# A change to a kernel

A Trainium2 kernel in raw Bass. Each change is traced through the code before it is run; then its result is given, and at the end why.

## The inputs

From the reference program:

~~~python
D_MODEL = 1024
BATCH = 1
SEQ = 256
DEPTH = 2
N_MIXERS = 2
D_FF = 2816
HG_HEADS = 8
HG_KEY = D_MODEL // HG_HEADS
HG_VAL = D_MODEL // HG_HEADS
HG_CHUNK = 64
FOX_HEADS = 16
FOX_HEAD_DIM = D_MODEL // FOX_HEADS
Q_BLOCK = 128
N_HG_LAYERS = (DEPTH + 1) // 2
N_FOX_LAYERS = DEPTH // 2
EPS = 1e-6
MASK_VALUE = -1e30
MIN_GATE = 1e-30
DEPTH_2 = 1
CHUNK = 64
SB_HEADS = 8
SB_HEAD_DIM = 64
SB_WIDTH = SB_HEADS * SB_HEAD_DIM
DA_HEADS = 4
DA_HEAD_DIM = 64
DA_V_DIM = 2 * DA_HEAD_DIM
DA_QK_WIDTH = DA_HEADS * 2 * DA_HEAD_DIM
DA_V_WIDTH = DA_HEADS * DA_V_DIM
N_SUB = 3
NEG = -1e30
IN_SIZES = (SB_WIDTH, SB_WIDTH, SB_WIDTH, DA_QK_WIDTH, DA_QK_WIDTH, DA_V_WIDTH, D_MODEL, D_MODEL)
IN_WIDTH = sum(IN_SIZES)
IN_SPLITS = tuple(int(v) for v in np.cumsum(IN_SIZES)[:-1])
_drawn_inputs = setup_inputs
def setup_inputs(seed=0):
    out = dict(first_inputs(seed))
    for name, value in second_inputs(seed + 1).items():
        if name != "x":
            out[name + "_2"] = value
    return out
def setup_inputs(seed=0):
    import zlib
    import numpy as np
    out = dict(_drawn_inputs(seed))
    spreads = {}
    factors = {'fox_q_norm_g': 7.245,
     'fox_k_norm_g': 8.0,
     'b_ada_2': 4.715,
     'da_lambda_q1_2': 40.574,
     'da_lambda_k1_2': 64.0,
     'da_lambda_q2_2': 2.96,
     'da_subln_2': 12.908}
    for name, (base, spread) in spreads.items():
        noise = np.random.default_rng([zlib.crc32(name.encode()), seed]).standard_normal(out[name].shape)
        drawn = base * np.exp(spread * noise) if base else spread * noise
        out[name] = __import__('jax').numpy.asarray(drawn.astype(out[name].dtype))
    for name, factor in factors.items():
        out[name] = (out[name] * factor).astype(out[name].dtype)
    return out
~~~

## The kernel

This version passes the check below. Parts that the changes do not touch are left out, as marked.

~~~python
import math
from contextlib import ExitStack
import numpy as np
import concourse.bass as bass
import concourse.mybir as mybir
from concourse.alu_op_type import AluOpType as ALU
F32 = mybir.dt.float32
F32R = mybir.dt.float32r
U8 = mybir.dt.uint8
ACT = mybir.ActivationFunctionType
AX_X = mybir.AxisListType.X
P = 128
T = 256
TILES = T // P
D = 1024
KD = D // P
F = 2816
FC = 256
NF = F // FC
COLS = 512
HALF = D // COLS
SLOT = 4 * COLS
SLOTS = 4
EPS = 1e-6
HG_H = 8
FOX_H, FOX_D = 16, 64
SB_H, SB_D = 8, 64
DA_H, DA_D, DA_V = 4, 64, 128
CHUNK = 64
LAMBDA_INIT = 0.8 - 0.6 * math.exp(-0.3 * 0)
# ... lines 31 to 40 left out
UP_BANK, HT_BANK, SMALL_BANK = 4, 6, 7
CONSTS = ("ident", "ones", "cum", "neg_suffix", "neg_ones", "before", "before_add", "no_mask", "causal_add")
LEVELS = (0, 64, 32, 16, 8, 4, 2, 1)
def shape_tables():
# ... lines 45 to 52 left out
    levels = []
# ... lines 54 to 56 left out
    levels = np.concatenate(levels, axis=1).astype(np.float32)
# ... lines 58 to 60 left out
        for first, n, at in ((0, P, 0), (P, T, P)):
# ... lines 62 to 65 left out
    def __init__(self, kind, chunks, filled, seen, name, turned=None, norm=None):
        self.kind, self.chunks, self.filled = kind, chunks, tuple(filled)
        self.ffn, self.kept = seen["ffn"], seen["kept"]
        self.result = seen["result"]
        self.name, self.turned, self.norm = name, turned, norm
def plan():
    filled, stages = [0] * SLOTS, []
    seen = {"ffn": 0, "kept": 0, "result": 0}
    def add(kind, chunks, **more):
# ... lines 75 to 102 left out
        self.engine, self.sem, self.n = engine, sem, 0
# ... lines 104 to 113 left out
def build(nc, a, out):
# ... lines 115 to 117 left out
    with ctx:
        def sb(name, shape, dtype=F32):
            return ctx.enter_context(nc.sbuf_tensor(name, shape, dtype))
        def sem(name):
            return ctx.enter_context(nc.semaphore(name))
# ... lines 123 to 125 left out
        raw = sb("raw", [P, SLOTS, SLOT])
        w_hi = sb("w_hi", [P, SLOTS, SLOT], F32R)
        w_lo = sb("w_lo", [P, SLOTS, SLOT], F32R)
        gate = sb("gate", [P, TILES, FC])
        hidden = sb("hidden", [P, TILES, FC])
        hT_hi = sb("hT_hi", [P, 2, T], F32R)
# ... lines 132 to 138 stand in the diff
        mod_gate = sb("mod_gate", [P, 3, KD])
        c_silu = sb("c_silu", [P, KD])
        lb = sb("lb", [P, 6, HG_H])
        small = sb("small", [P, 512])
# ... lines 143 to 149 stand in the diff
        ident = C["ident"]
        ROWS_A = 116
# ... lines 152 to 157 left out
        n_ss, n_std, n_rstd = small[:, 0:4], small[:, 4:8], small[:, 8:12]
        eps_col = small[:, 12:13]
# ... lines 160 to 166 stand in the diff
                                        for i in range(4))
        d_ss, d_std, d_rstd = (small[:, 464 + 8 * i:472 + 8 * i] for i in range(3))
        def region(at, *shape):
            n = math.prod(shape)
            r = arena[:, at:at + n]
# ... lines 172 to 183 left out
        hg_p = region(0, TILES, 4 * D)
        hg_g0, hg_g1 = region(0, 2048), region(4096, 2048)
        hg_qT, hg_kT, hg_b = region(8192, 2048), region(10240, 2048), region(12288, 2048)
# ... lines 187 to 199 stand in the diff
        tm_r = [0, 1536, 5120, 6656]
# ... lines 201 to 204 left out
        split_used = [sem(f"split_used{s}") for s in range(SLOTS)]
        x_loaded = [sem("x_loaded0"), sem("x_loaded1")]
        ident_loaded, rows_loaded, consts_loaded = sem("ident_loaded"), sem("rows_loaded"), sem("consts_loaded")
        levels_loaded = sem("levels_loaded")
        small_loaded = sem("small_loaded")
        cols_turned, cols_ready = sem("cols_turned"), sem("cols_ready")
        c_ready, eps_ready, lb_exp = sem("c_ready"), sem("eps_ready"), sem("lb_exp")
        lam_sum, lam_exp, lam_one, lam_wide, lam_ready = (sem(n) for n in (
            "lam_sum", "lam_exp", "lam_one", "lam_wide", "lam_ready"))
        zf_loaded, zf_rounded, zf_split = sem("zf_loaded"), sem("zf_rounded"), sem("zf_split")
        lb_diff, levels_ready = sem("lb_diff"), sem("levels_ready")
# ... lines 216 to 219 left out
        actT_hi_ready, actT_ready = sem("actT_hi_ready"), sem("actT_ready")
# ... lines 221 to 227 stand in the diff
        gates0_done = sem("gates0_done")
# ... lines 229 to 236 left out
            "hg_f", "hg_ln", "hg_kT_ready", "hg_b_ready", "hg_zeroed"))
# ... lines 238 to 245 stand in the diff
            "fx_scored", "fx_max", "fx_exp", "fx_pT", "fx_pT_act", "fx_pT_dve", "fx_pv", "fx_gate", "fx_o"))
# ... lines 247 to 269 left out
        def acc(half, t):
            return ps[:, HALF * t + half, :]
# ... lines 272 to 274 left out
        def result_done(engine, st, t):
            if t == 0:
                engine.wait_ge(result0_done, st.result + 1)
            else:
                engine.wait_ge(split_used[3], st.filled[3] + (2 if st.kind == "ffn" else 1))
# ... lines 280 to 288 left out
        def _(sp):
# ... lines 290 to 292 left out
            def up_weights(st, c):
                w_gate, w_up, _ = ffn_w[st.ffn]
                for half, (s, n) in enumerate((first_slot(st, c), (1, st.filled[1] + c))):
# ... lines 296 to 299 left out
                    nc.sync.dma_start(to[:, :, FC:COLS], w_up[:, ks, bass.ds(c * FC, FC)]).then_inc(raw_loaded[s], 16)
            def down_weights(st, c, s, fills):
                free(s, st.filled[s] + fills)
                rows = ffn_w[st.ffn][2].rearrange("(c k p) n -> p c k n", p=P, k=2)[:, bass.ds(c, 1), :, :]
                to = raw[:, s:s + 1, :].rearrange("p c (k n) -> p c k n", k=2)
                for k in range(2):
                    nc.sync.dma_start(to[:, :, k, :], rows[:, :, k, :]).then_inc(raw_loaded[s], 16)
            def proj_pair(st, i):
                for s in range(SLOTS):
# ... lines 309 to 311 left out
                    for part in range(2):
                        ks = slice(k + 2 * part, k + 2 * part + 2)
                        nc.sync.dma_start(to[:, 2 * part:2 * part + 2, :],
                                          proj_w[st.name][:, ks, bass.ds(c * COLS, COLS)]).then_inc(raw_loaded[s], 16)
# ... lines 316 to 348 left out
        @block.gpsimd
# ... lines 350 to 357 stand in the diff
                    .then_inc(lo_ready[s], 1)
# ... lines 359 to 364 stand in the diff
            pool.wait_ge(hg_kT_ready, 1)
            for n, h in enumerate(LEVELS[1:] + (P,)):
# ... lines 367 to 375 left out
            def ada_unit(piece, i, s):
# ... lines 377 to 383 left out
                nc.gpsimd.tensor_tensor(r[:, 0:4, :], r[:, 0:4, :], r[:, 4:8, :], ALU.add).then_inc(ada_by4, 1)
                pool.wait_ge(ada_by4, n + 1)
                nc.gpsimd.tensor_tensor(r[:, 0:2, :], r[:, 0:2, :], r[:, 2:4, :], ALU.add).then_inc(ada_by2, 1)
# ... lines 387 to 409 left out
        def _(pe):
            def three(to, hi, lo, whi, wlo, start, stop):
                nc.tensor.matmul(to, hi, whi, start=start, stop=False, skip_group_check=True)
                nc.tensor.matmul(to, hi, wlo, start=False, stop=False, skip_group_check=True)
                return nc.tensor.matmul(to, lo, whi, start=False, stop=stop, skip_group_check=True)
# ... lines 415 to 425 left out
            def tile_product(st, to, b, t, between=None):
                tok = slice(t * P, (t + 1) * P)
                for k in range(KD):
# ... lines 429 to 436 left out
                    if k % 4 == 3 and t == TILES - 1:
                        last.then_inc(split_used[s], 1)
# ... lines 439 to 450 left out
            def ffn(st):
                filled, n = st.filled, st.ffn * NF
                def up(c, s):
                    if s == 0 and positive(2 * (n + c)):
                        pe.wait_ge(hidden_ready, 2 * (n + c))
                    slot, fills = (1, filled[1] + c) if s else first_slot(st, c)
                    pe.wait_ge(lo_ready[slot], fills + 1)
                    for t in range(TILES):
                        for kk in range(4):
                            k = 4 * s + kk
                            w = slice(kk * COLS, (kk + 1) * COLS)
                            tok = slice(t * P, (t + 1) * P)
                            last = three(ps[:, UP_BANK + t, :], actT_hi[:, k, tok], actT_lo[:, k, tok],
                                         w_hi[:, slot, w], w_lo[:, slot, w], k == 0, k == KD - 1)
# ... lines 465 to 490 stand in the diff
                first_chunk(st, [ps[:, UP_BANK + t, :] for t in range(TILES)], up0_done)
# ... lines 492 to 494 left out
                turn_hidden(0)
                up(1, 1)
                down(0, True)
                with pe.Fori(2, NF - 1) as c:
                    up(c, 0)
                    turn_hidden(c - 1)
                    up(c, 1)
                    down(c - 1, False)
                up(NF - 1, 0)
# ... lines 504 to 519 stand in the diff
                filled = st.filled
                def chunk(i, b):
# ... lines 522 to 524 left out
                    for s in (2 * b, 2 * b + 1):
                        pe.wait_ge(lo_ready[s], filled[s] + i + 1)
                        for t in range(TILES):
                            tok = slice(t * P, (t + 1) * P)
# ... lines 529 to 535 left out
                        last.then_inc(split_used[s], 1)
# ... lines 537 to 543 left out
            def gate_part(st, b, half, t, to):
                s, n = 2 * b + half, st.chunks // 2
                tok = slice(t * P, (t + 1) * P)
# ... lines 547 to 551 left out
                if t == TILES - 1:
                    last.then_inc(split_used[s], 1)
# ... lines 554 to 559 left out
            def out_proj(st, src):
                turn_tile(st, src, 0)
                tile_product(st, acc(0, 0), 0, 0, lambda: turn_tile(st, src, 1))
                tile_product(st, acc(1, 0), 1, 0).then_inc(result0_done, 1)
# ... lines 564 to 580 left out
                    last = nc.tensor.matmul(ps[:, HT_BANK + k // 4, (k % 4) * P:(k % 4 + 1) * P], C["ones"],
                                            gate_diag[:, k, :], start=True, stop=True)
                last.then_inc(gate_wide, 1)
            def hgrn(st):
# ... lines 585 to 626 left out
                pe.wait_ge(hg_masked, len(LEVELS) + 1)
# ... lines 628 to 635 left out
            def fox(st):
# ... lines 637 to 639 left out
                pe.wait_ge(small_loaded, 16 * 5)
                for t in range(TILES):
                    to = ps[:, SMALL_BANK, t * FOX_H:(t + 1) * FOX_H]
# ... lines 643 to 660 stand in the diff
                    for k in range(KD):
                        for t in range(TILES):
                            pe.wait_ge(fx_normed, t + 1)
                            last = nc.tensor.transpose(
                                ps[:, 4 * kind + k // 2, (k % 2) * T + t * P:(k % 2) * T + (t + 1) * P],
                                fx_p[:, t, kind * D + k * P:kind * D + (k + 1) * P], ident)
# ... lines 667 to 670 left out
                def score(g):
                    if g:
                        pe.wait_ge(fx_max, g)
# ... lines 674 to 686 stand in the diff
                    pe.wait_ge(fx_exp, 8 * (g + 1))
                    if g == 0:
# ... lines 689 to 718 left out
                for g in range(4):
                    turn_p(g)
                    if g + 2 < 4:
                        score(g + 2)
# ... lines 723 to 729 stand in the diff
                starts = (0, 512, 1536, 2048)
# ... lines 731 to 739 left out
                def sb_scores(j):
                    if j >= 2:
                        pe.wait_ge(sb_w, 2 * (j - 1))
                    for hh in range(2):
                        rows = slice(64 * hh, 64 * hh + 64)
# ... lines 745 to 772 left out
                def gates(n):
                    for _ in range(n):
                        b, half, t = parts.pop(0)
# ... lines 776 to 789 left out
                def da_scores(h):
# ... lines 791 to 793 left out
                    for sub in range(2):
                        rows = slice(64 * sub, 64 * sub + 64)
# ... lines 796 to 832 left out
            def branch(st):
                pe.wait_ge(yd_ready, 2)
                for s in range(SLOTS):
                    pe.wait_ge(lo_ready[s], st.filled[s] + 1)
                    for t in range(TILES):
                        tok = slice(t * P, (t + 1) * P)
# ... lines 839 to 867 left out
        def _(act):
            step = InOrder(act, act_step)
            def split_hi(s, n):
                act.wait_ge(raw_loaded[s], 32 * (n + 1))
                if positive(n):
                    act.wait_ge(split_used[s], n)
                nc.scalar.copy(w_hi[:, s, :], raw[:, s, :]).then_inc(hi_ready[s], 1)
            def turn(st, b):
                act.wait_ge(turned, 4 * st.turned + b + 1)
                src, ks, tok = turned_bank(b)
# ... lines 878 to 894 left out
            def norm(st, t):
# ... lines 896 to 902 left out
                nc.scalar.activation(n_std[:, t:t + 1], n_ss[:, t:t + 1], ACT.Sqrt, bias=eps_col, scale=1.0 / D).then_inc(stds, 1)
            def post(st, t):
                i = st.result - 6
                if i < 0:
                    return
                result_done(act, st, t)
                nc.scalar.activation(junk[:, t, :].rearrange("p (h n) -> p h n", h=HALF), ps[:, HALF * t:HALF * t + HALF, :],
                                     ACT.Square, accum_out=n_ss[:, 2 + t:3 + t]).then_inc(post_sq, 1)
                act.wait_ge(post_sq, 2 * i + t + 1)
                nc.scalar.activation(n_std[:, 2 + t:3 + t], n_ss[:, 2 + t:3 + t], ACT.Sqrt, bias=eps_col, scale=1.0 / D)\
                    .then_inc(post_std, 1)
            def load_sqrt():
                nc.scalar.activation(sqrt_col, eps_col, ACT.Sqrt).then_inc(sqrt_loaded, 1)
            def second_chunk(st):
# ... lines 917 to 927 stand in the diff
                    if b == 2:
# ... lines 929 to 941 left out
            def wide(st):
                if st.norm >= 6:
                    act.wait_ge(gate_wide, st.norm - 6 + 1)
                    act.wait_ge(ada_summed, ADA_N * 3)
                    nc.scalar.copy(gate_row.rearrange("p (h n) -> p h n", h=HALF), ps[:, HT_BANK:HT_BANK + 2, :])\
                        .then_inc(gate_row_ready, 1)
# ... lines 948 to 954 stand in the diff
                    nc.scalar.activation(gate[:, 0, :], ps[:, UP_BANK, 0:FC], ACT.Silu).then_inc(gate_ready, 1)
                    act.wait_ge(split_used[1], filled[1] + c + 1)
                    nc.scalar.activation(gate[:, 1, :], ps[:, UP_BANK + 1, 0:FC], ACT.Silu).then_inc(gate_ready, 1)
# ... lines 958 to 960 left out
                with act.Fori(1, NF - 1) as c:
                    split_hi(2, filled[2] + c - 1)
                    turned_hi(c - 1)
                    split_hi(0, filled[0] + c)
                    silu(c)
                    split_hi(1, filled[1] + c + 1)
                split_hi(2, filled[2] + NF - 2)
# ... lines 968 to 986 stand in the diff
                    for b in range(2):
                        for s in ((2, 3), (0, 1))[b]:
                            split_hi(s, filled[s] + i + b)
                        act.wait_ge(proj0_done, st.kept + 2 * i + b + 1)
                        nc.scalar.copy(keep[:, 0, bass.ds((2 * i + b) * COLS, COLS)], acc(b, 0)).then_inc(kept0, 1)
# ... lines 992 to 999 left out
            def gates(st, b, t, keep, func, bank, ready):
                if t == 0:
                    act.wait_ge(gates0_done, 2 * ("hg_in", "fox_in", "tm_in").index(st.name) + b + 1)
                else:
                    act.wait_ge(split_used[2 * b + 1], st.filled[2 * b + 1] + st.chunks // 2)
                at = (st.chunks - 2 + b) * COLS
                nc.scalar.activation(keep[:, t, at:at + COLS], bank(b, t), func).then_inc(ready, 1)
            def hgrn(st):
                for b in range(4):
                    act.wait_ge(hg_turned, b + 1)
                    nc.scalar.activation(hg_qT[:, b * COLS:(b + 1) * COLS], ps[:, b, :], ACT.Silu).then_inc(hg_q, 1)
# ... lines 1011 to 1022 left out
                for n in range(len(LEVELS)):
                    g = (hg_g0, hg_g1)[n % 2]
                    act.wait_ge(hg_diff, 2 * n + 2)
                    nc.scalar.activation(g, g, ACT.Exp).then_inc(hg_decay, 1)
# ... lines 1027 to 1039 left out
            def fox(st):
# ... lines 1041 to 1043 left out
                for t in range(TILES):
                    nc.scalar.activation(fx_sq[:, t, :], fx_p[:, t, 0:2 * D], ACT.Square).then_inc(fx_squared, 1)
                act.wait_ge(fx_z, 1)
# ... lines 1047 to 1052 stand in the diff
                    gates(st, b, t, fx_p, ACT.Sigmoid, acc, fx_gate)
                for b in range(4):
# ... lines 1055 to 1070 left out
                for g in range(4):
                    act.wait_ge(fx_pT, g + 1)
                    nc.scalar.copy(fx_s[g % 2][:, 0:COLS], ps[:, 3, :]).then_inc(fx_pT_act, 1)
# ... lines 1074 to 1078 left out
            def token_mixer(st):
# ... lines 1080 to 1093 left out
                def weights(j):
# ... lines 1095 to 1097 left out
                    nc.scalar.activation(diag, diag, ACT.Exp).then_inc(sb_w, 1)
                    nc.scalar.activation(w[:, :, P:T], ps[:, 2 * (j % 2):2 * (j % 2) + 2, P:T], ACT.Exp).then_inc(sb_w, 1)
# ... lines 1100 to 1126 left out
                for h in range(DA_H):
# ... lines 1128 to 1132 left out
                    nc.scalar.copy(region(tm_r[2 * (h % 2) + 1], P + T), ps[:, 6 + h % 2, 0:P + T]).then_inc(da_pT_ready, 1)
# ... lines 1134 to 1151 left out
            nc.scalar.dma_start(ident, a["consts"][:, 0:P]).then_inc(ident_loaded, 16)
# ... lines 1153 to 1160 left out
            for v in (a["fox_q_norm_g"], a["fox_k_norm_g"]):
                for i in range(2):
                    nc.scalar.dma_start(rows_a[at:at + 1, i * FOX_D:(i + 1) * FOX_D], v).then_inc(rows_loaded, 16)
# ... lines 1164 to 1172 stand in the diff
            act.wait_ge(eps_ready, 1)
            load_sqrt()
            after_out(None, stages[0])
            act.wait_ge(cols_ready, 1)
            nc.scalar.activation(c_silu[:, :], c_cols, ACT.Silu).then_inc(c_ready, 1)
# ... lines 1178 to 1184 stand in the diff
                nxt = following[id(st)]
                if st.kind == "ffn":
                    ffn(st)
# ... lines 1188 to 1208 left out
        def _(dve):
            step = InOrder(dve, dve_step)
            def split_lo(s, n):
                dve.wait_ge(hi_ready[s], n + 1)
                nc.vector.tensor_tensor(w_lo[:, s, :], raw[:, s, :], w_hi[:, s, :].bitcast(F32), ALU.subtract)\
                    .then_inc(lo_ready[s], 1)
            def turn(st, b):
                dve.wait_ge(actT_hi_ready, 4 * st.turned + b + 1)
                src, ks, tok = turned_bank(b)
                lo, hi = actT_lo[:, ks, tok], actT_hi[:, ks, tok].bitcast(F32)
# ... lines 1219 to 1263 left out
            def residual(st, t):
                if st.result < 6:
                    result_done(dve, st, t)
                    for half in range(HALF):
                        at = x[:, t, half * COLS:(half + 1) * COLS]
                        last = nc.vector.scalar_tensor_tensor(at, acc(half, t), 1.0 if st.kind == "out" else 0.5, at,
                                                              ALU.mult, ALU.add)
                        if half == 0:
                            step.mark(last)
                    step.wait()
                    last.then_inc(x_ready, 1)
                else:
                    dve.wait_ge(post_std, 2 * (st.result - 6) + t + 1)
                    step(nc.vector.reciprocal(n_rstd[:, 2 + t:3 + t], n_std[:, 2 + t:3 + t]))
                    for half in range(HALF):
                        at = slice(half * COLS, (half + 1) * COLS)
                        step.mark(nc.vector.scalar_tensor_tensor(xn[:, t, at], acc(half, t), n_rstd[:, 2 + t:3 + t],
                                                                 gate_row[:, at], ALU.mult, ALU.mult))
                    step.wait()
                    nc.vector.tensor_tensor(x[:, t, :], x[:, t, :], xn[:, t, :], ALU.add).then_inc(x_ready, 1)
            def second_chunk(st):
# ... lines 1285 to 1296 stand in the diff
                for b in range(1, 4):
# ... lines 1298 to 1313 left out
            def ffn(st):
                filled, n = st.filled, st.ffn * NF
                def turned_lo(c):
                    dve.wait_ge(hT_hi_ready, st.ffn * (NF - 1) + c + 1)
                    nc.vector.tensor_tensor(hT_lo[:, :, :], ps[:, HT_BANK, :].rearrange("p (f t) -> p f t", f=2),
                                            hT_hi[:, :, :].bitcast(F32), ALU.subtract).then_inc(hT_ready, 1)
                def product(c):
                    for t in range(TILES):
                        dve.wait_ge(gate_ready, 2 * (n + c) + t + 1)
                        nc.vector.tensor_tensor(hidden[:, t, :], gate[:, t, :], ps[:, UP_BANK + t, FC:COLS], ALU.mult)\
                            .then_inc(hidden_ready, 1)
# ... lines 1325 to 1327 left out
                with dve.Fori(1, NF - 1) as c:
                    split_lo(2, filled[2] + c - 1)
                    turned_lo(c - 1)
                    split_lo(0, filled[0] + c)
                    product(c)
                    split_lo(1, filled[1] + c + 1)
                split_lo(2, filled[2] + NF - 2)
# ... lines 1335 to 1349 stand in the diff
                    for b in range(2):
                        for s in ((2, 3), (0, 1))[b]:
                            split_lo(s, filled[s] + i + b)
                        dve.wait_ge(split_used[2 * b + 1], filled[2 * b + 1] + i + 1)
                        nc.vector.tensor_copy(keep[:, 1, bass.ds((2 * i + b) * COLS, COLS)], acc(b, 1)).then_inc(kept1, 1)
# ... lines 1355 to 1358 left out
            def hgrn(st):
                dve.wait_ge(consts_loaded, 16)
                dve.wait_ge(levels_ready, 1)
# ... lines 1362 to 1376 left out
                nc.vector.tensor_copy(small[:, 501:502], eps_col).then_inc(hg_kT_ready, 1)
# ... lines 1378 to 1381 left out
                    step.mark(nc.vector.tensor_tensor_scan(hg_b[:, at], C["ones"], hg_sc_flat[:, at], 0.0, ALU.mult, ALU.add))
                step.wait()
                nc.vector.tensor_copy(small[:, 502:503], eps_col).then_inc(hg_b_ready, 1)
                spans = LEVELS[1:] + (P,)
                def halves(r, h):
                    return r.rearrange("p (n two h) -> p n two h", two=2, h=h)
                def diffs(n):
# ... lines 1389 to 1396 left out
                    else:
                        nc.vector.tensor_tensor(g[:, :, 1, :], second, r, ALU.subtract).then_inc(hg_diff, 1)
                    nc.vector.tensor_tensor(g[:, :, 0, :], r, first, ALU.subtract).then_inc(hg_diff, 1)
# ... lines 1400 to 1403 left out
                def masked(n):
# ... lines 1405 to 1417 left out
                    nc.vector.tensor_copy(small[:, 503:504], eps_col).then_inc(hg_masked, 1)
# ... lines 1419 to 1430 left out
                for t in range(TILES):
                    dve.wait_ge(hg_sq, t + 1)
                    n = slice(t * HG_H, (t + 1) * HG_H)
                    nc.vector.tensor_reduce(h_ss[:, n], hg_g0[:, t * D:(t + 1) * D].rearrange("p (g n) -> p g n", n=P),
                                            AX_X, ALU.add).then_inc(hg_mean, 1)
# ... lines 1436 to 1450 left out
                split_lo(3, nxt.filled[3])
                for b in range(4):
                    turn(by_name["hg_out"], b)
            def fox(st):
# ... lines 1455 to 1467 stand in the diff
                    qk = fx_p[:, t, 0:2 * D].rearrange("p (g n) -> p g n", n=FOX_D)
                    nc.vector.tensor_tensor(qk, qk, f_rstd[:, 32 * t:32 * t + 32].unsqueeze(2).to_broadcast([P, 32, FOX_D]),
# ... lines 1470 to 1516 left out
                for t in range(TILES):
                    dve.wait_ge(fx_gate, 4)
                    o = fx_p[:, t, 2 * D:3 * D]
                    nc.vector.tensor_tensor(o, o, fx_p[:, t, 3 * D:4 * D], ALU.mult).then_inc(src_ready, 1)
                for b in range(4):
                    turn(by_name["fox_out"], b)
            def token_mixer(st):
                dve.wait_ge(lam_wide, 1)
                nc.vector.tensor_scalar(neg_lam_col, ps[:, SMALL_BANK, 0:1], -1.0, None, ALU.mult).then_inc(lam_ready, 1)
# ... lines 1526 to 1565 left out
                def difference(h):
# ... lines 1567 to 1574 left out
                    for qb, at in blocks:
                        nc.vector.scalar_tensor_tensor(p[:, 0, at], p[:, 1, at], d_rinv[:, h, 2 * qb + 1:2 * qb + 2], p[:, 0, at],
                                                       ALU.mult, ALU.add).then_inc(da_p, 1)
# ... lines 1578 to 1586 left out
                nc.vector.tensor_reduce(d_ss, region(tm_r[2], 8, DA_V), AX_X, ALU.add).then_inc(yd_mean, 1)
# ... lines 1588 to 1594 left out
                for b in range(2):
                    dve.wait_ge(yd_hi, b + 1)
                    nc.vector.scalar_tensor_tensor(actT_lo[:, 4 + 2 * b:6 + 2 * b, :], ps[:, b, :].rearrange("p (k t) -> p k t", k=2),
                                                   subln_s_col, actT_hi[:, 4 + 2 * b:6 + 2 * b, :].bitcast(F32), ALU.mult,
                                                   ALU.subtract).then_inc(yd_ready, 1)
            def branch(st):
                dve.wait_ge(tm_gates, 2)
                for half in range(HALF):
                    for s in (2 * half, 2 * half + 1):
                        dve.wait_ge(split_used[s], st.filled[s] + 1)
# ... lines 1605 to 1631 left out
            nc.vector.tensor_tensor(lb[:, 0, :], lb_cols, lb_cols, ALU.subtract).then_inc(lb_diff, 1)
            dve.wait_ge(lb_exp, 1)
            step(nc.vector.reciprocal(lb[:, 2, :], lb[:, 1, :]))
            step(nc.vector.tensor_tensor(lb[:, 3, :], lb[:, 1, :], lb[:, 2, :], ALU.mult))
            step(nc.vector.tensor_tensor(lb[:, 4, :], lb[:, 3, :], lb[:, 3, :], ALU.subtract))
# ... lines 1637 to 1650 stand in the diff
                if st.kind == "ffn":
                    ffn(st)
# ... lines 1653 to 1683 left out
~~~

## The check

Each version is built for the chip and then run in the instruction-level simulator with its race detector on. The run must end, and the outputs must be finite and agree with the reference within bounds. A version can fail by a data race, a semaphore race, a deadlock, NaN or inf, wrong values, a read of memory that it has not written, or a refusal by the build. The simulator fills memory that was never written with NaN and refuses most reads of bytes that still belong to an earlier tile.

## Change 1, to the kernel above

~~~diff
--- before.py
+++ after.py
@@ -132,7 +132,6 @@
         hT_lo = sb("hT_lo", [P, 2, T], F32R)
         arena = sb("arena", [P, 17408])
         consts = sb("consts_sb", [P, len(CONSTS) * P])
-        levels = sb("levels_sb", [P, len(LEVELS) * P], U8)
         cols = sb("cols", [P, 192])
         modc = sb("modc", [P, 3, 3, KD])
         mod_scale = sb("mod_scale", [P, 3, KD])
@@ -143,7 +142,9 @@
         zf_raw = sb("zf_raw", [P, KD, FOX_H])
         zf_hi = sb("zf_hi", [P, KD, FOX_H], F32R)
         zf_lo = sb("zf_lo", [P, KD, FOX_H], F32R)
-        one_row = sb("one_row", [1, 328])
+        one_row = sb("one_row", [1, FOX_H + 8])
+        hT_last_hi = sb("hT_last_hi", [P, 2, P], F32R)
+        hT_last_lo = sb("hT_last_lo", [P, 2, P], F32R)
         ps = ctx.enter_context(nc.psum_tensor("ps", [P, 8, COLS], F32))
         C = {n: consts[:, i * P:(i + 1) * P] for i, n in enumerate(CONSTS)}
         causal_wide = consts[:, 7 * P:9 * P]
@@ -160,7 +161,9 @@
         lam_col, neg_lam_col, q_g8_col, subln_s_col = (small[:, 13 + i:14 + i] for i in range(4))
         sqrt_col = small[:, 17:18]
         f_ss, f_std, f_rstd = small[:, 32:96], small[:, 96:160], small[:, 160:224]
-        f_e, f_lf = (small[:, 224 + 32 * i:256 + 32 * i].rearrange("p (t h) -> p t h", t=2) for i in range(2))
+        f_e = small[:, 224:256].rearrange("p (t h) -> p t h", t=2)
+        f_lf = small[:, 256:512].rearrange("p (t c) -> p t c", t=2)
+        f_lf4 = f_lf.rearrange("p t (q c) -> p t q c", q=4)
         f_nmax, f_sum, f_rinv, f_max = (small[:, 32 + 32 * i:64 + 32 * i] for i in range(4))
         h_ss, h_std, h_rstd = (small[:, 352 + 16 * i:368 + 16 * i] for i in range(3))
         d_max, d_nmax, d_sum, d_rinv = (small[:, 400 + 16 * i:416 + 16 * i].rearrange("p (h n) -> p h n", h=DA_H)
@@ -187,13 +190,18 @@
         hg_sc = region(14336, TILES, HG_H, P)
         hg_sc_flat = region(14336, 2048)
         levels_raw = region(14336, len(LEVELS) * P)
+        levels = hidden.rearrange("p t f -> p (t f)")[:, 0:len(LEVELS) * P // 4].bitcast(U8)
+        lam_row = arena[0:1, 8192:8192 + 4 * SB_D]
+        fox_b = one_row[0:1, 0:FOX_H]
+        lam_one_col, lam_sums, lam_exps = (one_row[0:1, FOX_H + a:FOX_H + b] for a, b in ((0, 1), (1, 3), (3, 5)))
         hg_cross = region(16384, HG_H, P)
         hg_o = region(4096, TILES, D)
         fx_p = region(0, TILES, 4 * D)
         fx_sq = region(8192, TILES, 2 * D)
         fx_qT, fx_kT = region(8192, KD, T), region(10240, KD, T)
         fx_s = [region(0, 1536), region(4096, 1536)]
-        fx_negc = gate[0:FOX_H, 0, :]
+        fx_negc = hT_lo[:, 0, :]
+        fx_pick = hT_lo[:, 1, 0:FOX_H]
         tm_p = region(0, TILES, TM_IN)
         tm_qaT, tm_kaT, tm_qdT, tm_kdT = (region(10240 + 1024 * i, 4, T) for i in range(4))
         tm_bias = region(14336, DA_H, P + T)
@@ -221,7 +229,7 @@
         up0_done = sem("up0_done")
         gate_ready, hidden_ready = sem("gate_ready"), sem("hidden_ready")
         hT_turned, hT_hi_ready, hT_ready = sem("hT_turned"), sem("hT_hi_ready"), sem("hT_ready")
-        hT0_used, hT_last_hi, hT_last_ready = sem("hT0_used"), sem("hT_last_hi"), sem("hT_last_ready")
+        hT_last_rounded, hT_last_ready = sem("hT_last_rounded"), sem("hT_last_ready")
         result0_done = sem("result0_done")
         proj0_done = sem("proj0_done")
         kept0, kept1 = sem("kept0"), sem("kept1")
@@ -238,8 +246,8 @@
         hg_diff, hg_decay, hg_kmul, hg_qmul, hg_scored, hg_masked = (sem(n) for n in (
             "hg_diff", "hg_decay", "hg_kmul", "hg_qmul", "hg_scored", "hg_masked"))
         hg_out, hg_sq, hg_mean, hg_std, hg_gate = (sem(n) for n in ("hg_out", "hg_sq", "hg_mean", "hg_std", "hg_gate"))
-        fx_z, fx_sp, fx_lf, fx_c, fx_negc_ready = (sem(n) for n in (
-            "fx_z", "fx_sp", "fx_lf", "fx_c", "fx_negc_ready"))
+        fx_z, fx_sp, fx_lf, fx_c, fx_negc_hi, fx_negc_ready = (sem(n) for n in (
+            "fx_z", "fx_sp", "fx_lf", "fx_c", "fx_negc_hi", "fx_negc_ready"))
         fx_squared, fx_mean, fx_std, fx_normed, fx_turned, fx_qT_ready, fx_kT_ready = (sem(n) for n in (
             "fx_squared", "fx_mean", "fx_std", "fx_normed", "fx_turned", "fx_qT_ready", "fx_kT_ready"))
         fx_scored, fx_max, fx_exp, fx_pT, fx_pT_act, fx_pT_dve, fx_pv, fx_gate, fx_o = (sem(n) for n in (
@@ -350,8 +358,6 @@
         def _(pool):
             step = InOrder(pool, pool_step)
             nc.gpsimd.memset(eps_col, EPS).then_inc(eps_ready, 1)
-            pool.wait_ge(levels_loaded, 16)
-            nc.gpsimd.tensor_copy(levels[:, :], levels_raw).then_inc(levels_ready, 1)
             def split_lo(s, n):
                 pool.wait_ge(hi_ready[s], n + 1)
                 nc.gpsimd.tensor_tensor(w_lo[:, s, :], raw[:, s, :], w_hi[:, s, :].bitcast(F32), ALU.subtract)\
@@ -359,6 +365,9 @@
             def split_gate_weights(st):
                 for s in (2, 3):
                     split_lo(s, st.filled[s] + st.chunks // 2 - 1)
+            pool.wait_ge(levels_loaded, 16)
+            pool.wait_ge(hT_turned, NF + 1)
+            nc.gpsimd.tensor_copy(levels, levels_raw).then_inc(levels_ready, 1)
             split_gate_weights(by_name["hg_in"])
             pool.wait_ge(hg_b_ready, 1)
             nc.gpsimd.memset(hg_sc_flat, 0.0).then_inc(hg_zeroed, 1)
@@ -465,26 +474,31 @@
                         if s == 1 and t == 0:
                             last.then_inc(up0_done, 1)
                     last.then_inc(split_used[slot], 1)
-                def turn_hidden(c, halves=[ps[:, HT_BANK, f * T:(f + 1) * T] for f in range(2)]):
+                def turn_hidden(c):
                     pe.wait_ge(hidden_ready, 2 * (n + c + 1))
                     for f in range(2):
                         for t in range(TILES):
-                            last = nc.tensor.transpose(halves[f][:, t * P:(t + 1) * P],
+                            last = nc.tensor.transpose(ps[:, HT_BANK, f * T + t * P:f * T + (t + 1) * P],
                                                        hidden[:, t, f * P:(f + 1) * P], ident)
+                    last.then_inc(hT_turned, 1)
+                def turn_hidden_tile(c, t):
+                    pe.wait_ge(hidden_ready, 2 * (n + c) + t + 1)
+                    for f in range(2):
+                        last = nc.tensor.transpose(ps[:, HT_BANK + t, f * P:(f + 1) * P], hidden[:, t, f * P:(f + 1) * P],
+                                                   ident)
                     last.then_inc(hT_turned, 1)
                 def down(c, start):
                     pe.wait_ge(hT_ready, st.ffn * (NF - 1) + c + 1)
                     pe.wait_ge(lo_ready[2], filled[2] + c + 1)
                     for f in range(2):
-                        last = down_half(2, f, start)
+                        for t in range(TILES):
+                            last = down_half(2, f, t, start and f == 0)
                     last.then_inc(split_used[2], 1)
-                def down_half(s, f, start, tiles=range(TILES), stop=False):
-                    for t in tiles:
-                        tok = slice(t * P, (t + 1) * P)
-                        for half in range(HALF):
-                            w = slice(f * D + half * COLS, f * D + (half + 1) * COLS)
-                            last = three(acc(half, t), hT_hi[:, f, tok], hT_lo[:, f, tok], w_hi[:, s, w],
-                                         w_lo[:, s, w], start and f == 0, stop)
+                def down_half(s, f, t, start=False, stop=False, hi=hT_hi, lo=hT_lo, at=0):
+                    tok = slice((t - at) * P, (t - at + 1) * P)
+                    for half in range(HALF):
+                        w = slice(f * D + half * COLS, f * D + (half + 1) * COLS)
+                        last = three(acc(half, t), hi[:, f, tok], lo[:, f, tok], w_hi[:, s, w], w_lo[:, s, w], start, stop)
                     return last
                 if n:
                     pe.wait_ge(hidden_ready, 2 * n)
@@ -504,16 +518,19 @@
                 turn_hidden(NF - 2)
                 up(NF - 1, 1)
                 pe.wait_ge(hT_ready, (st.ffn + 1) * (NF - 1))
+                turn_hidden_tile(NF - 1, 0)
                 pe.wait_ge(lo_ready[2], filled[2] + NF - 1)
-                down_half(2, 0, False).then_inc(hT0_used, 1)
-                turn_hidden(NF - 1, [ps[:, HT_BANK + f, 0:T] for f in range(2)])
-                down_half(2, 1, False).then_inc(split_used[2], 1)
                 pe.wait_ge(lo_ready[3], filled[3] + 2)
                 for t in range(TILES):
                     for f in range(2):
-                        if t == 0:
-                            pe.wait_ge(hT_last_ready, 2 * st.ffn + f + 1)
-                        last = down_half(3, f, False, (t,), f == 1)
+                        last = down_half(2, f, t)
+                    if t == 0:
+                        turn_hidden_tile(NF - 1, 1)
+                    else:
+                        last.then_inc(split_used[2], 1)
+                    pe.wait_ge(hT_last_ready, 2 * st.ffn + t + 1)
+                    for f in range(2):
+                        last = down_half(3, f, t, stop=f == 1, hi=hT_last_hi, lo=hT_last_lo, at=t)
                     last.then_inc(split_used[3] if t else result0_done, 1)
                 turn_next(st, 0)
             def proj(st):
@@ -643,18 +660,18 @@
                     tok = slice(t * P, (t + 1) * P)
                     for k in range(KD):
                         three(to, actT_hi[:, k, tok], actT_lo[:, k, tok], zf_hi[:, k, :], zf_lo[:, k, :], k == 0, False)
-                    last = nc.tensor.matmul(to, C["ones"][0:1, :], one_row[0:1, 0:FOX_H], start=False, stop=True,
+                    last = nc.tensor.matmul(to, C["ones"][0:1, :], fox_b, start=False, stop=True,
                                             skip_group_check=True)
                 last.then_inc(fx_z, 1)
                 gate_chunk(st, 0)
-                pe.wait_ge(fx_lf, 1)
-                to = ps[0:FOX_H, HT_BANK, 0:T]
+                pe.wait_ge(fx_lf, 3)
+                to = ps[:, HT_BANK, 0:T]
                 nc.tensor.matmul(to[:, 0:P], f_lf[:, 0, :], C["cum"], start=True, stop=True)
                 nc.tensor.matmul(to[:, P:T], f_lf[:, 0, :], C["ones"], start=True, stop=False)
                 nc.tensor.matmul(to[:, P:T], f_lf[:, 1, :], C["cum"], start=False, stop=True).then_inc(fx_c, 1)
                 for half in range(2):
                     gate_part(st, 1, half, 0, acc(1, 0))
-                pe.wait_ge(fx_negc_ready, 1)
+                pe.wait_ge(fx_negc_ready, 2)
                 for kind in (1, 0):
                     if kind == 0:
                         pe.wait_ge(fx_gate, 3)
@@ -674,13 +691,13 @@
                     for hh in range(4):
                         h = fox_head(g, hh)
                         rows = slice(64 * (h % 2), 64 * (h % 2) + 64)
-                        sel = ident[0:FOX_H, h:h + 1].to_broadcast([FOX_H, P])
+                        sel = fx_pick[rows, h:h + 1].to_broadcast([64, P])
                         for qb, to in ((0, ps[:, 0, hh * P:(hh + 1) * P]),
                                        (1, ps[:, 1 + hh // 2, (hh % 2) * T:(hh % 2 + 1) * T])):
                             keys = slice(0, (qb + 1) * P)
                             nc.tensor.matmul(to, fx_qT[rows, h // 2, qb * P:(qb + 1) * P], fx_kT[rows, h // 2, keys],
                                              start=True, stop=False, skip_group_check=True)
-                            last = nc.tensor.matmul(to, sel, fx_negc[:, keys], start=False, stop=True,
+                            last = nc.tensor.matmul(to, sel, fx_negc[rows, keys], start=False, stop=True,
                                                     skip_group_check=True)
                     last.then_inc(fx_scored, 1)
                 def turn_p(g):
@@ -723,7 +740,7 @@
                     weigh(g)
             def token_mixer(st):
                 pe.wait_ge(lam_one, 1)
-                nc.tensor.matmul(ps[:, SMALL_BANK, 0:1], C["ones"][0:1, :], one_row[0:1, 320:321], start=True, stop=True)\
+                nc.tensor.matmul(ps[:, SMALL_BANK, 0:1], C["ones"][0:1, :], lam_one_col, start=True, stop=True)\
                     .then_inc(lam_wide, 1)
                 wait_kept(st)
                 pe.wait_ge(lam_ready, 1)
@@ -917,11 +934,12 @@
                 if st.kind == "ffn":
                     split_hi(3, st.filled[3])
             def after_ffn(st, nxt):
-                for t in range(TILES):
-                    post(st, t)
+                post(st, 0)
                 if nxt is None:
+                    post(st, 1)
                     return
                 norm(nxt, 0)
+                post(st, 1)
                 turn(nxt, 0)
                 norm(nxt, 1)
                 for b in range(1, 4):
@@ -948,7 +966,7 @@
             def ffn(st):
                 filled, n = st.filled, st.ffn * NF
                 def turned_hi(c):
-                    act.wait_ge(hT_turned, n + c + 1)
+                    act.wait_ge(hT_turned, st.ffn * (NF + 1) + c + 1)
                     nc.scalar.copy(hT_hi[:, :, :], ps[:, HT_BANK, :].rearrange("p (f t) -> p f t", f=2)).then_inc(hT_hi_ready, 1)
                 def silu(c):
                     act.wait_ge(up0_done, n + c + 1)
@@ -968,19 +986,19 @@
                 turned_hi(NF - 2)
                 split_hi(3, filled[3] + 1)
                 silu(NF - 1)
+                def last_hi(t):
+                    act.wait_ge(hT_turned, st.ffn * (NF + 1) + NF + t)
+                    if t:
+                        act.wait_ge(result0_done, st.result + 1)
+                    nc.scalar.copy(hT_last_hi[:, :, :], ps[:, HT_BANK + t, 0:2 * P].rearrange("p (f t) -> p f t", f=2))\
+                        .then_inc(hT_last_rounded, 1)
+                last_hi(0)
                 nxt = following[id(st)]
                 if nxt is not None:
                     split_hi(0, nxt.filled[0])
+                    split_hi(1, nxt.filled[1])
                 load_sqrt()
-                act.wait_ge(hT_turned, n + NF)
-                for f in range(2):
-                    if f == 0:
-                        act.wait_ge(hT0_used, st.ffn + 1)
-                    else:
-                        act.wait_ge(split_used[2], filled[2] + NF - 1)
-                    nc.scalar.copy(hT_hi[:, f, :], ps[:, HT_BANK + f, 0:T]).then_inc(hT_last_hi, 1)
-                if nxt is not None:
-                    split_hi(1, nxt.filled[1])
+                last_hi(1)
             def proj(st, keep):
                 filled = st.filled
                 def pair(i):
@@ -1047,6 +1065,8 @@
                 step(nc.scalar.activation(f_e, ps[:, SMALL_BANK, 0:2 * FOX_H].rearrange("p (t h) -> p t h", t=2), ACT.Abs))
                 step(nc.scalar.activation(f_e, f_e, ACT.Exp, scale=-1.0))
                 nc.scalar.activation(f_e, f_e, ACT.Ln, bias=1.0).then_inc(fx_sp, 1)
+                act.wait_ge(fx_c, 1)
+                nc.scalar.mul(fx_negc, ps[:, HT_BANK, 0:T], -1.0).then_inc(fx_negc_hi, 1)
                 act.wait_ge(fx_mean, 2)
                 nc.scalar.activation(f_std, f_ss, ACT.Sqrt, bias=eps_col, scale=1.0 / FOX_D).then_inc(fx_std, 1)
                 for b, t in ((0, 0), (0, 1), (1, 0)):
@@ -1164,9 +1184,9 @@
                 at += 1
             nc.scalar.dma_start(rows_a[at:at + 1, :], a["da_subln_2"]).then_inc(rows_loaded, 16)
             nc.scalar.dma_start(rows_b[0:72, :], a["b_ada_2"].rearrange("l (k p) -> (l k) p", p=P)).then_inc(rows_loaded, 16)
-            nc.scalar.dma_start(one_row[0:1, 0:FOX_H], a["fox_b_f"]).then_inc(small_loaded, 16)
+            nc.scalar.dma_start(fox_b, a["fox_b_f"]).then_inc(small_loaded, 16)
             for i, v in enumerate(("q1", "k1", "q2", "k2")):
-                nc.scalar.dma_start(one_row[0:1, 64 + 64 * i:128 + 64 * i], a[f"da_lambda_{v}_2"]).then_inc(small_loaded, 16)
+                nc.scalar.dma_start(lam_row[:, DA_D * i:DA_D * (i + 1)], a[f"da_lambda_{v}_2"]).then_inc(small_loaded, 16)
             nc.scalar.dma_start(zf_raw[:, :, :], tiled(a["fox_w_in"][0])[:, :, 4 * D:FOX_IN]).then_inc(zf_loaded, 16)
             nc.scalar.dma_start(consts[:, P:], a["consts"][:, P:]).then_inc(consts_loaded, 16)
             nc.scalar.dma_start(levels_raw, a["levels"]).then_inc(levels_loaded, 16)
@@ -1178,7 +1198,7 @@
             act.wait_ge(lb_diff, 1)
             nc.scalar.activation(lb[:, 1, :], lb[:, 0, :], ACT.Exp).then_inc(lb_exp, 1)
             act.wait_ge(lam_sum, 2)
-            nc.scalar.activation(one_row[0:1, 323:325], one_row[0:1, 321:323], ACT.Exp).then_inc(lam_exp, 1)
+            nc.scalar.activation(lam_exps, lam_sums, ACT.Exp).then_inc(lam_exp, 1)
             act.wait_ge(zf_loaded, 16)
             nc.scalar.copy(zf_hi[:, :, :], zf_raw[:, :, :]).then_inc(zf_rounded, 1)
             for st in stages:
@@ -1285,12 +1305,17 @@
                 if st.kind == "ffn":
                     split_lo(3, st.filled[3])
             def after_ffn(st, nxt):
+                if st.result < 6:
+                    residual(st, 0)
+                    last_lo(st, 1)
+                else:
+                    last_lo(st, 1)
+                    residual(st, 0)
                 if nxt is None:
-                    residual(st, 0)
                     residual(st, 1)
                     return
-                residual(st, 0)
                 norm(nxt, 0)
+                split_lo(1, nxt.filled[1])
                 residual(st, 1)
                 turn(nxt, 0)
                 norm(nxt, 1)
@@ -1335,15 +1360,14 @@
                 turned_lo(NF - 2)
                 split_lo(3, filled[3] + 1)
                 product(NF - 1)
+                last_lo(st, 0)
                 nxt = following[id(st)]
                 if nxt is not None:
                     split_lo(0, nxt.filled[0])
-                for f in range(2):
-                    dve.wait_ge(hT_last_hi, 2 * st.ffn + f + 1)
-                    nc.vector.tensor_tensor(hT_lo[:, f, :], ps[:, HT_BANK + f, 0:T], hT_hi[:, f, :].bitcast(F32),
-                                            ALU.subtract).then_inc(hT_last_ready, 1)
-                if nxt is not None:
-                    split_lo(1, nxt.filled[1])
+            def last_lo(st, t):
+                dve.wait_ge(hT_last_rounded, 2 * st.ffn + t + 1)
+                nc.vector.tensor_tensor(hT_last_lo[:, :, :], ps[:, HT_BANK + t, 0:2 * P].rearrange("p (f t) -> p f t", f=2),
+                                        hT_last_hi[:, :, :].bitcast(F32), ALU.subtract).then_inc(hT_last_ready, 1)
             def proj(st, keep):
                 filled = st.filled
                 def pair(i):
@@ -1455,13 +1479,21 @@
                 dve.wait_ge(fx_z, 1)
                 z = ps[:, SMALL_BANK, 0:2 * FOX_H].rearrange("p (t h) -> p t h", t=2)
                 dve.wait_ge(fx_sp, 1)
-                nc.vector.scalar_tensor_tensor(f_lf, z, 0.0, f_e, ALU.min, ALU.subtract).then_inc(fx_lf, 1)
+                nc.vector.memset(f_lf4[:, :, :, FOX_H:], 0.0).then_inc(fx_lf, 1)
+                nc.vector.scalar_tensor_tensor(f_lf4[:, :, :, 0:FOX_H], z.unsqueeze(2).to_broadcast([P, 2, 4, FOX_H]), 0.0,
+                                               f_e.unsqueeze(2).to_broadcast([P, 2, 4, FOX_H]), ALU.min, ALU.subtract)\
+                    .then_inc(fx_lf, 1)
+                nc.vector.tensor_reduce(fx_pick, ident.rearrange("p (q c) -> p c q", q=4)[:, 0:FOX_H, :], AX_X, ALU.add)\
+                    .then_inc(fx_lf, 1)
                 for t in range(TILES):
                     dve.wait_ge(fx_squared, t + 1)
                     nc.vector.tensor_reduce(f_ss[:, 32 * t:32 * t + 32], fx_sq[:, t, :].rearrange("p (g n) -> p g n", n=FOX_D),
                                             AX_X, ALU.add).then_inc(fx_mean, 1)
-                dve.wait_ge(fx_c, 1)
-                nc.vector.tensor_scalar(fx_negc, ps[0:FOX_H, HT_BANK, 0:T], -1.0, None, ALU.mult).then_inc(fx_negc_ready, 1)
+                dve.wait_ge(fx_negc_hi, 1)
+                for q in (1, 3):
+                    rest = fx_negc[32 * q:32 * q + 32, :]
+                    nc.vector.scalar_tensor_tensor(rest, ps[32 * q:32 * q + 32, HT_BANK, 0:T], -1.0, rest.bitcast(F32),
+                                                   ALU.mult, ALU.subtract).then_inc(fx_negc_ready, 1)
                 dve.wait_ge(fx_std, 1)
                 step(nc.vector.reciprocal(f_rstd, f_std))
                 for t in range(TILES):
@@ -1637,14 +1669,13 @@
             step(nc.vector.tensor_scalar(lb[:, 5, :], lb[:, 4, :], -1.0, 1.0, ALU.mult, ALU.add))
             dve.wait_ge(small_loaded, 16 * 5)
             for i in range(2):
-                q = one_row[0:1, 64 + 128 * i:128 + 128 * i]
-                k = one_row[0:1, 128 + 128 * i:192 + 128 * i]
-                nc.vector.tensor_tensor_reduce(q, q, k, 1.0, 0.0, ALU.mult, ALU.add, one_row[0:1, 321 + i:322 + i])\
+                q, k = (lam_row[:, DA_D * n:DA_D * (n + 1)] for n in (2 * i, 2 * i + 1))
+                nc.vector.tensor_tensor_reduce(q, q, k, 1.0, 0.0, ALU.mult, ALU.add, lam_sums[:, i:i + 1])\
                     .then_inc(lam_sum, 1)
             dve.wait_ge(zf_rounded, 1)
             nc.vector.tensor_tensor(zf_lo[:, :, :], zf_raw[:, :, :], zf_hi[:, :, :].bitcast(F32), ALU.subtract).then_inc(zf_split, 1)
             dve.wait_ge(lam_exp, 1)
-            nc.vector.scalar_tensor_tensor(one_row[0:1, 320:321], one_row[0:1, 323:324], LAMBDA_INIT, one_row[0:1, 324:325],
+            nc.vector.scalar_tensor_tensor(lam_one_col, lam_exps[:, 0:1], LAMBDA_INIT, lam_exps[:, 1:2],
                                            ALU.add, ALU.subtract).then_inc(lam_one, 1)
             for st in stages:
                 nxt = following[id(st)]
~~~

### Trace

1. Hunks in order.
- SBUF: the tensor `levels` goes, `one_row` shrinks to 24 columns, and `hT_last_hi`/`hT_last_lo` [P,2,P] F32R arrive.
- Views: `f_lf` becomes `small[:, 256:512]`. `levels` becomes a U8 view of `hidden`. `lam_row` lies in the arena at 8192. `fx_negc` and `fx_pick` lie in `hT_lo`.
- Semaphores: `hT0_used` goes, the semaphore `hT_last_hi` becomes `hT_last_rounded`, and `fx_negc_hi` is new.
- Pool: the levels copy moves behind `pool.wait_ge(hT_turned, NF + 1)`.
- PE: the last FFN chunk is turned per token tile into banks 6 and 7. Fox uses a 128-row `to`, a wait for 3 on `fx_lf` and 2 on `fx_negc_ready`, and a 64-row selector.
- ACT: `after_ffn` is reordered, `turned_hi` counts from `st.ffn * (NF + 1)`, `last_hi` is new, and `fx_negc` is written here.
- DVE: `last_lo` is new, `split_lo(1)` moves, and the fox gate is replicated over four quadrants.

2. Space. Removed per partition: 1024 B of levels and 304*4 = 1216 B of `one_row`. Added: 2 tensors of 1024 B. Net is -192 B, so space closes.

3. Counts of `hT_turned`, NF = 11. In one FFN the turns of chunks 0..9 give 10, tile 0 gives 11, tile 1 gives 12.
- FFN 0: `turned_hi(0)` waits 1, `turned_hi(9)` waits 10, and `last_hi(t)` waits 0*12+11+t, so 11 and 12.
- FFN 1: `turned_hi(0)` waits 13 and `last_hi` waits 23 and 24.
- All increments come from PE, whose matmuls complete in order. The counts agree.

4. Bank 6 at the tail. `turn_hidden_tile(10, 0)` overwrites the bank that held chunk 9. PE first passes `pe.wait_ge(hT_ready, (st.ffn + 1) * (NF - 1))`, whose tenth increment is DVE's read of that bank, itself after ACT's copy. Tile 1 goes to bank 7, so ACT and DVE read bank 6 while PE writes bank 7. ACT and DVE are chained by `hT_last_rounded`. No collision is seen.

5. Tail order, deadlock question.
- PE: tile 0 turned (needs `hidden_ready` 2(n+10)+1), slot 2 products for t=0, tile 1 turned, wait `hT_last_ready` 2*ffn+1, slot 3 products, then `result0_done`.
- ACT: `silu(10)`, `last_hi(0)`, splits of slots 0 and 1, `load_sqrt`, `last_hi(1)`.
- DVE: `product(10)`, `last_lo(0)`, `split_lo(0)`, then `after_ffn`.

PE's first wait on `hT_last_ready` needs only `last_hi(0)` and `last_lo(0)`, neither behind anything later. ACT's slot 0 and 1 splits need `split_used[0]` and `split_used[1]`, posted by `up(10,0)` and `up(10,1)`. The SP lines that order the next stage's loads are left out.

For t=1, `last_hi(1)` needs `result0_done`, which needs `hT_last_ready` only for t=0. `last_lo(1)` follows, then PE's second wait of 2*ffn+2 is met. There is no cycle.

6. Reuse of `hT_last_hi`/`hT_last_lo` by tile 1. `act.wait_ge(result0_done, st.result + 1)` puts ACT's write after PE's t=0 products, and those came after DVE's `last_lo(0)`. DVE's second write follows `hT_last_rounded`, so it inherits that order in both branches. Both overwrites are closed.

7. `after_ffn` with result >= 6. DVE does `last_lo(1)` before `residual(st, 0)`. The latter waits `post_std` 2i+1, from ACT's `post(st,0)`, which follows `last_hi(1)`. ACT then does `norm(nxt,0)`, needing `x_ready` from residual 0, and only then `post(st,1)`, needing `split_used[3]` at filled+2 from PE. DVE's `norm(nxt,0)` and `split_lo(1)` precede residual 1, and slot 1's hi half was issued by ACT before `last_hi(1)`. `post_sq` waits stay 2i+1 and 2i+2 in order. With result < 6, `residual(0)` needs only `result0_done`. Both branches advance.

8. `down_half` arithmetic. The last chunk has `at=t`, so `tok` is 0:128 in a [P,2,P] tensor. The ordinary call keeps 0:128 or 128:256. `start` is true only for chunk 0 with f=0, and each accumulator gets f=0 before f=1. The sums are the same terms as before.

9. `levels` over `hidden`. 8*128/4 = 256 F32 columns make 1024 bytes in U8, the old width. Pool writes after `hT_turned` 12, when FFN 0's last transpose has read `hidden`.

Could hgrn come before FFN 0, making a deadlock? The plan lines are left out. The 0.5 residual factor for FFNs against 1.0 for "out", with six results before the second model, indicates FFN, mixer, FFN, so FFN 0 comes first. Pool's next printed work, `split_gate_weights(hg_in)`, is later anyway.

DVE passes `dve.wait_ge(levels_ready, 1)` at the start of hgrn, and the next writer of `hidden` is DVE's own `product`. Source `levels_raw` must survive in the arena at 14336..15359 through FFN 0. The printed users of that region belong to hgrn and later. The regions on lines 172 to 183 are unseen.

10. `lam_row`, arena 8192..8447, partition 0. Four 64-element DMAs fill it, and `small_loaded` 80 precedes DVE's products. Indices (0,1) and (2,3) match q1,k1 and q2,k2. The view `hg_qT` reuses the bytes much later. `one_row` columns are 0:16, 16, 17:19, 19:21, all within 24.

11. Fox algebra. `f_lf4` has the 16 heads at the head of each 32 columns and zeros in the rest, so all 128 columns are written before PE passes `fx_lf` 3. The cumulative product puts c in rows 32q+h. ACT writes rounded -c to all rows. DVE replaces rows 32..63 and 96..127 by -c minus that rounded value. `fx_pick[p,c]` sums ident over q, giving 1 where p mod 32 equals c. With rows 0:64 or 64:128 the selector adds the hi row and the lo row of head h: -c. Unused rows 16..31 hold 0, so no NaN.

12. Fox order. ACT's `fx_c` wait comes after `fx_sp` and `fx_squared`, which DVE needs; DVE's `fx_mean` comes before its wait on `fx_negc_hi`. PE's `fx_c` needs only DVE's three `fx_lf` steps. No cycle is formed. Both DVE reads of bank 6 follow ACT's read, and PE refills banks 4..7 only after `fx_negc_ready` 2. Earlier PE reads of `hT_lo` precede `fx_z`. The next FFN's `turned_lo` follows a PE turn issued after all scores.

13. `small[:, 256:512]` covers `h_ss` (352..), the `d_*` columns and 501..503. The h columns and markers belong to hgrn, before fox; the d columns belong to the token mixer, after. Live fox statistics end at column 256. No overlap in time.

14. Legality. The new `scalar_tensor_tensor` on `z.unsqueeze(2)` has one PSUM input and three free dims [2,4,16] with a zero step. The Trainium skill says three 3-D patterns leave no immediate in the tensor-tensor layout; it does not give the limit for this instruction. `tensor_reduce` adds into an F32R output, each sum holding at most one 1; whether the builder counts F32R as low precision is not stated. The quadrant starts 32 and 96 match between the SBUF input and output, with a single SBUF input, so the two-input hang rule does not apply.

15. Weighing. No printed line yields a race, cycle or wrong term. The riskiest new access is the second rounding into `hT_last_hi`, closed by `act.wait_ge(result0_done, st.result + 1)`. What remains is a builder refusal of the fox operands in step 14, ahead of an unseen arena overlap. The forecast is a pass.

Verdict before the run: it passes the check (chance of passing: 71 in 100).

### Result

The version was refused by the build.

~~~text
AssertionError: scalar_tensor_tensor: in0 lowers to [[4096, 128], [16, 2], [0, 4], [1, 16]], which has 3 free dimensions of more than one element; the compiler back end takes at most two besides the partition dimension (contiguous dimensions merge: slice or rearrange the operand so that they do, or issue one scalar_tensor_tensor per outer index) (the compiler back end: "ScalarTensorTensor instruction requires 2D or 3D inputs")
  line 1712, in kernel: build(nc, dram, out)
  line 1228, in build: @block.vector
  line 1690, in _: fox(st)
  line 1483, in fox: nc.vector.scalar_tensor_tensor(f_lf4[:, :, :, 0:FOX_H], z.unsqueeze(2).to_broadcast([P, 2, 4, FOX_H]), 0.0,
~~~

## Trying a fix

Step 14 found it. Its [2,4,16] operand is the refused in0, whose steps 16, 0 and 1 cannot merge; the limit is two free dimensions. One instruction per token tile leaves [4,16], and PE's `fx_lf` count must rise from 3 to 4.

~~~diff
--- before.py
+++ after.py
@@ -665,5 +665,5 @@
                 last.then_inc(fx_z, 1)
                 gate_chunk(st, 0)
-                pe.wait_ge(fx_lf, 3)
+                pe.wait_ge(fx_lf, 4)
                 to = ps[:, HT_BANK, 0:T]
                 nc.tensor.matmul(to[:, 0:P], f_lf[:, 0, :], C["cum"], start=True, stop=True)
@@ -1481,7 +1481,8 @@
                 dve.wait_ge(fx_sp, 1)
                 nc.vector.memset(f_lf4[:, :, :, FOX_H:], 0.0).then_inc(fx_lf, 1)
-                nc.vector.scalar_tensor_tensor(f_lf4[:, :, :, 0:FOX_H], z.unsqueeze(2).to_broadcast([P, 2, 4, FOX_H]), 0.0,
-                                               f_e.unsqueeze(2).to_broadcast([P, 2, 4, FOX_H]), ALU.min, ALU.subtract)\
-                    .then_inc(fx_lf, 1)
+                for t in range(TILES):
+                    nc.vector.scalar_tensor_tensor(f_lf4[:, t, :, 0:FOX_H], z[:, t, :].unsqueeze(1).to_broadcast([P, 4, FOX_H]), 0.0,
+                                                   f_e[:, t, :].unsqueeze(1).to_broadcast([P, 4, FOX_H]), ALU.min, ALU.subtract)\
+                        .then_inc(fx_lf, 1)
                 nc.vector.tensor_reduce(fx_pick, ident.rearrange("p (q c) -> p c q", q=4)[:, 0:FOX_H, :], AX_X, ALU.add)\
                     .then_inc(fx_lf, 1)
~~~

Each instruction now has free dimensions [4,16] on all three operands, and both together write the same columns as before. The increments are memset 1, tiles 2, reduction 1, so PE's wait for 4 covers every writer. Space is unchanged. The memset merges to two dimensions. The reduction into F32R `fx_pick` and the later rounding pair were not yet built and may hide a second refusal; a race elsewhere is also possible. A pass is more likely. Chance of passing: 70 in 100.

The patched version was refused by the build.

~~~text
ValueError: Not accumulating in float32! This might be a precision bug. Fix or silence `with nc.allow_low_precision(reason=...):`
  line 1713, in kernel: build(nc, dram, out)
  line 1228, in build: @block.vector
  line 1691, in _: fox(st)
  line 1487, in fox: nc.vector.tensor_reduce(fx_pick, ident.rearrange("p (q c) -> p c q", q=4)[:, 0:FOX_H, :], AX_X, ALU.add)\
~~~

### A second try, on top of the first

The first fault is gone: the patched pair at `f_lf4` built, and a refusal it had hidden now shows. The message names the `tensor_reduce` with `ALU.add` into `fx_pick` for not accumulating in float32. Change 1 made `fx_pick` a view of `hT_lo`, whose dtype is F32R, so the sum over the four quadrants of `ident` has an F32R output. A repair has to sum into an F32 tensor and round to F32R in a separate instruction, because PE multiplies `fx_pick` with the F32R `fx_negc`. Silencing the check would only hide the type. `step` holds the copy until the sum is complete, and the copy carries the `fx_lf` increment. A new tensor of 16 columns avoids guessing which columns of `small` are free.

~~~diff
--- before.py
+++ after.py
@@ -144,4 +144,5 @@
         zf_lo = sb("zf_lo", [P, KD, FOX_H], F32R)
         one_row = sb("one_row", [1, FOX_H + 8])
+        fx_pick_sum = sb("fx_pick_sum", [P, FOX_H])
         hT_last_hi = sb("hT_last_hi", [P, 2, P], F32R)
         hT_last_lo = sb("hT_last_lo", [P, 2, P], F32R)
@@ -1485,6 +1486,7 @@
                                                    f_e[:, t, :].unsqueeze(1).to_broadcast([P, 4, FOX_H]), ALU.min, ALU.subtract)\
                         .then_inc(fx_lf, 1)
-                nc.vector.tensor_reduce(fx_pick, ident.rearrange("p (q c) -> p c q", q=4)[:, 0:FOX_H, :], AX_X, ALU.add)\
-                    .then_inc(fx_lf, 1)
+                step(nc.vector.tensor_reduce(fx_pick_sum[:, :], ident.rearrange("p (q c) -> p c q", q=4)[:, 0:FOX_H, :], AX_X,
+                                             ALU.add))
+                nc.vector.tensor_copy(fx_pick, fx_pick_sum[:, :]).then_inc(fx_lf, 1)
                 for t in range(TILES):
                     dve.wait_ge(fx_squared, t + 1)
~~~

The sum now lands in F32 and only `tensor_copy` writes F32R; zeros and ones survive that rounding. The `fx_lf` total stays 4: memset, two tiles, copy. The new tensor takes 64 bytes per partition against the 192 that change 1 freed. Still unbuilt are the in-place `scalar_tensor_tensor` pair on `fx_negc` and the later DVE code, and the simulator has yet to run, so a race or a wrong value may remain. A pass is still the likelier outcome. Chance of passing: 76 in 100.

The patched version passed the check.

The run confirms both mends for the check: the build accepts the sum in F32 with the copy into `fx_pick`, and the simulated run ends with agreeing outputs; it was not run on a chip. The patch cures the fault. It gives up 64 of the 192 freed bytes per partition, and DVE now waits for the sum before the copy. That wait comes from `step`, whose class `InOrder` is among the left-out lines. The second try said that a repair has to sum into F32; that is too strict, because the message also offers `nc.allow_low_precision`. Here that would have been sound too, since each sum holds at most one 1. The second mend therefore leaves the values of `fx_pick` as they would have been and only meets the builder's precision check; the first mend removes a form that the compiler back end does not take. The `fx_lf` count was never tested apart from the other hunks. No other printed place needs mending.

## Why change 1 failed

The first rule comes from the message: `scalar_tensor_tensor` takes at most two free dimensions of more than one element besides the partition, counted after contiguous ones merge. Before the change `f_lf`, `z` and `f_e` each covered 2 tiles of 16 heads, with no zero-step dimension between them.

The second rule comes from the first try's run: outside `nc.allow_low_precision`, the builder refuses an adding `tensor_reduce` whose output is not float32, and F32R counts as not float32. Before the change no such reduction stood here: the selector was read directly from `ident`, and `fx_negc` lay in the F32 tensor `gate`. The sums of zeros and ones would have been exact in either type, but the rule goes by the output's dtype. Summing in F32 and rounding with `tensor_copy` satisfies it.

On a chip. The build refuses this version, so no program exists and nothing reaches a chip.

The trace in hindsight. The false conclusion is the forecast of a pass in step 15. Step 14 raised two questions and left them open, and both turned out to be refusals.

It named the right instruction and wrote out its "three free dims [2,4,16] with a zero step", then left the limit open. Step 15 forecast a pass although a refusal of these operands was the leading remaining risk. The layout of three 3-D patterns that it cited has no immediate, while the refused instruction carries the immediate 0.0, so that layout could not decide the case. Every other printed `scalar_tensor_tensor` uses at most two free dimensions, a hint rather than proof.

Step 14 also left open whether F32R counts as low precision for the `tensor_reduce` into `fx_pick`. The first message could not answer, because the build stopped earlier; the second did.

Step 2 recounts correctly at a net of -192 bytes, and the semaphore counts of step 3 also hold.

To carry over. When an edit reshapes, slices or broadcasts an operand of `scalar_tensor_tensor`, lower each operand to step and count pairs, merge only contiguous dimensions, and check that at most two free dimensions of more than one element remain. When an edit gives an adding `tensor_reduce` an output that is not float32, such as F32R, sum into F32 and round in a separate instruction, or use `nc.allow_low_precision` with a reason where the precision is known to suffice, as with these zeros and ones.
